# A change to a kernel

A Trainium2 kernel in raw Bass. Each change is traced through the code before it is run; then its result is given, and at the end why.

## The inputs

From the reference program:

~~~python
D_MODEL = 1024
BATCH = 1
SEQ = 512
DEPTH = 2
CHUNK = 64
N_MIXERS = 4
Q_BLOCK = 128
EPS = 1e-6
NEG_INF = -1e30
CONV_WIDTH = 3
MLA_HEADS = 16
MLA_Q_LORA = 256
MLA_KV_LORA = 256
MLA_NOPE = 64
MLA_ROPE = 32
MLA_V = 64
ROPE_THETA = 10000.0
GMLP_BLOCK = 128
GMLP_HALF = 2 * D_MODEL
GMLP_GROUPS = 8
GMLP_GC = GMLP_HALF // GMLP_GROUPS
SWA_WINDOW = 128
WIN_CHUNKS = SWA_WINDOW // CHUNK
WIN_KEYS = WIN_CHUNKS * CHUNK
SWA_Q_HEADS = 16
SWA_KV_HEADS = 4
SWA_GROUP = SWA_Q_HEADS // SWA_KV_HEADS
SWA_HD = 64
REL_BUCKETS = 32
REL_MAX_DIST = 128
FFN_HIDDEN = ((8 * D_MODEL + 3 * 256 - 1) // (3 * 256)) * 256
kernel_name = "hybrid_chunk_causal_interleaved_trunk"
_drawn_inputs = setup_inputs
def setup_inputs(seed: int = 0) -> dict:
    key = jax.random.key(seed)
    ks = iter(jax.random.split(key, 40))
    f32 = jnp.float32
    def w(shape, fan_in):
        return jax.random.normal(next(ks), shape, f32) * fan_in ** -0.5
    def gain(shape):
        return 1.0 + 0.05 * jax.random.normal(next(ks), shape, f32)
    na, nb, ncm, nd = (n_layers_of(m) for m in range(N_MIXERS))
    d = D_MODEL
    return {
        "x": jax.random.normal(next(ks), (BATCH, SEQ, d), f32),
        "norm_mix_g": gain((DEPTH, d)),
        "norm_ffn_g": gain((DEPTH, d)),
        "ffn_w_gate": w((DEPTH, d, FFN_HIDDEN), d),
        "ffn_w_up": w((DEPTH, d, FFN_HIDDEN), d),
        "ffn_w_down": w((DEPTH, FFN_HIDDEN, d), FFN_HIDDEN),
        "final_norm_g": gain((d,)),
        "rel_bias": 0.5 * jax.random.normal(next(ks), (REL_BUCKETS, SWA_Q_HEADS), f32),
        "conv_w_in": w((na, d, 3 * d), d),
        "conv_w": w((na, CONV_WIDTH, d), CONV_WIDTH),
        "conv_w_out": w((na, d, d), d),
        "mla_w_dq": w((nb, d, MLA_Q_LORA), d),
        "mla_q_norm_g": gain((nb, MLA_Q_LORA)),
        "mla_w_uq": w((nb, MLA_Q_LORA, MLA_HEADS * (MLA_NOPE + MLA_ROPE)), MLA_Q_LORA),
        "mla_w_dkv": w((nb, d, MLA_KV_LORA + MLA_ROPE), d),
        "mla_kv_norm_g": gain((nb, MLA_KV_LORA)),
        "mla_w_ukv": w((nb, MLA_KV_LORA, MLA_HEADS * (MLA_NOPE + MLA_V)), MLA_KV_LORA),
        "mla_w_o": w((nb, MLA_HEADS * MLA_V, d), MLA_HEADS * MLA_V),
        "gmlp_w_in": w((ncm, d, 2 * GMLP_HALF), d),
        "gmlp_ln_g": gain((ncm, GMLP_HALF)),
        "gmlp_ln_b": 0.02 * jax.random.normal(next(ks), (ncm, GMLP_HALF), f32),
        "gmlp_w_s": w((ncm, GMLP_GROUPS, GMLP_BLOCK, GMLP_BLOCK), GMLP_BLOCK),
        "gmlp_b_s": gain((ncm, GMLP_GROUPS, GMLP_BLOCK)),
        "gmlp_w_out": w((ncm, GMLP_HALF, d), GMLP_HALF),
        "swa_w_qkv": w((nd, d, (SWA_Q_HEADS + 2 * SWA_KV_HEADS) * SWA_HD), d),
        "swa_sinks": jax.random.normal(next(ks), (nd, SWA_Q_HEADS), f32),
        "swa_w_o": w((nd, SWA_Q_HEADS * SWA_HD, d), SWA_Q_HEADS * SWA_HD),
    }
def setup_inputs(seed=0):
    import zlib
    import numpy as np
    out = dict(_drawn_inputs(seed))
    spreads = {}
    factors = {'mla_q_norm_g': 8.0, 'mla_kv_norm_g': 8.0}
    for name, (base, spread) in spreads.items():
        noise = np.random.default_rng([zlib.crc32(name.encode()), seed]).standard_normal(out[name].shape)
        drawn = base * np.exp(spread * noise) if base else spread * noise
        out[name] = __import__('jax').numpy.asarray(drawn.astype(out[name].dtype))
    for name, factor in factors.items():
        out[name] = (out[name] * factor).astype(out[name].dtype)
    return out
~~~

## The kernel

This version passes the check below. Parts that the changes do not touch are left out, as marked.

~~~python
from contextlib import ExitStack
import concourse.bass as bass
from concourse import mybir
F32 = mybir.dt.float32
F32R = mybir.dt.float32r
ACT = mybir.ActivationFunctionType
ALU = mybir.AluOpType
ds = bass.ds
P = 128
EPS = 1e-6
X_BANK, X_BANKS = 3, 4
STAT_BANK = 7
OPS = 7
X_OF = [0, 1, 2, 3, 5, 4, 6]
def make_plan():
    shape = {
# ... lines 17 to 24 left out
        "last": (6, 1, [0, 1, 2, 3, 0, 1], 4, [2, 3, 0, 1]),
# ... lines 26 to 28 left out
    last, count = {}, {}
    banks = []
    for name, (ub, n, unit_slots, tb, tile_banks) in shape.items():
        plan["unit0"][name] = len(slots)
        plan["tile0"][name] = len(banks)
        for i in range(n):
            for u in range(ub):
                s, v = unit_slots[u], len(slots)
                slots.append(s)
                prev_unit.append(last.get(s))
                count[s] = count.get(s, 0) + 1
                nth.append(count[s])
                last[s] = v
# ... lines 42 to 47 left out
    after, trigger = {}, -1
# ... lines 49 to 54 left out
def trunk_kernel(nc, w, consts, out):
    x_dram = w["x"].rearrange("b s d -> (b s) d")
    out_dram = out.rearrange("b s d -> (b s) d")
    S, D = x_dram.shape
    F = w["ffn_w_gate"].shape[2]
    DC = D // P
# ... lines 61 to 79 left out
                    ("tap0", DC), ("tap1", DC), ("tap2", DC), ("q_norm", LC), ("kv_norm", LC)):
        rows[name] = at
        at += n
    G_ROWS = at
    L_OFF = [P * j * (j + 1) // 2 for j in range(TB)]
    L_COLS = L_OFF[-1] + TB * P
    PT_OFF = {0: 0, 1: 512, 3: 896, 2: 1024}
    with ExitStack() as ctx:
        cursor = [0]
        ARENA = 207 * 1024
        arena = ctx.enter_context(nc.sbuf_tensor("arena", [P, ARENA // 4], F32))
        base = nc.sbuf_base - ARENA
        def place(name, dims, dt, offset=None):
            size = 4
            for n in dims[1:]:
                size *= n
            size = -(-size // 32) * 32
            if offset is None:
                offset = cursor[0]
                cursor[0] += size
            assert offset + size <= ARENA
            return nc.alloc_sbuf_tensor_at(name, dims, dt, offset=base + offset), offset, offset + size
        xT, _, _ = place("xT", [P, DC, S], F32)
        hid_lo, HL, HL_END = place("hid_lo", [P, FC, S], F32R)
        hid_hi, HID, HID_END = place("hid_hi", [P, FC, S], F32R)
        xg_hi, XG, _ = place("xg_hi", [P, DC, S], F32R)
        xg_lo, _, XG_END = place("xg_lo", [P, DC, S], F32R)
        wgt, WH, e = place("wgt", [P, 2, 4, 1024], F32R)
        wgt_hi, wgt_lo, WL = wgt[:, 0], wgt[:, 1], (WH + e) // 2
        raw, RAW, _ = place("raw", [P, 4, 1024], F32)
        inv, INV, _ = place("inv", [P, S], F32)
        sq, SQ, _ = place("sq", [P, S], F32)
        sq_sum, SQ_SUM, _ = place("sq_sum", [P, S], F32)
        ident_t, _, _ = place("ident", [P, P], F32)
        ident = ident_t[:, :]
        mean_r, _, _ = place("mean", [P, P], F32R)
        mean = mean_r[:, :].bitcast(F32)
        sum_hi, _, _ = place("sum_hi", [P, S], F32R, SQ)
        sum_lo, _, _ = place("sum_lo", [P, S], F32R, SQ_SUM)
        gain, _, _ = place("gain", [P, G_ROWS], F32)
        small, _, _ = place("small", [P, 64], F32)
        _, TMP, TMP_END = place("tmp_region", [P, 3848], F32)
        c_r, _, e = place("c_r", [P, S], F32, TMP)
        x_r, _, e = place("x_r", [P, S], F32, e)
        z, _, e = place("z", [P, S + 2], F32, e)
# ... lines 125 to 132 stand in the diff
        pair_raw, _, _ = place("pair_raw", [P, 2, DC, 2 * P], F32, RAW)
        op_w_hi, _, _ = place("op_w_hi", [P, 8, S], F32R, WH)
        op_w_lo, _, _ = place("op_w_lo", [P, 8, S], F32R, WL)
        w_sum, _, e = place("w_sum", [P, 4, S], F32, TMP)
        gate_u2, _, e2 = place("gate_u2", [P, 5, N], F32, e)
        gate, u2 = gate_u2[:, 0:4, :], gate_u2[:, 4, :]
        w_u3, _, e2 = place("w_u3", [P, 2, N], F32, e2)
        s1, _, _ = place("s1", [P, N], F32, WH + OPS * S * 4)
        assert e2 <= TMP_END
        res, _, _ = place("res", [P, S], F32, e)
        h, _, _ = place("h", [P, S], F32, TMP + 3 * S * 4)
        rope_s, _, e = place("rope_s", [P, S], F32, TMP + LC * S * 4)
        k_rope, _, e = place("k_rope", [P, S], F32, e)
        inv_lat, _, e = place("inv_lat", [P, S], F32, e)
        w_rope, _, e = place("w_rope", [P, DC, 2 * ROPE], F32, e)
        assert e <= TMP_END
        lat_square, _, _ = place("lat_square", [P, LC, S], F32, TMP)
        lat_sum_lo, _, e = place("lat_sum_lo", [P, S], F32R, TMP)
        lat_sum_hi, _, _ = place("lat_sum_hi", [P, S], F32R, e)
        lat_eps, _, _ = place("lat_eps", [P, S], F32, SQ)
        lat_mean, _, _ = place("lat_mean", [P, S], F32, SQ_SUM)
        x_nat, _, _ = place("x_nat", [P, TB, D], F32, HID)
        gain_rows, _, _ = place("gain_rows", [P, P], F32, HL)
        LAT = DC
        FREE_HI, FREE_LO = HID + (LAT + 2 * LC) * S * 4, HL + (LAT + 2 * LC) * S * 4
        k_T, _, e = place("k_T", [P, HEADS, S], F32, XG)
        assert e <= XG_END
        q_even, _, _ = place("q_even", [P, PAIRS, S], F32, HID)
        q_odd, _, _ = place("q_odd", [P, PAIRS, S], F32, HL)
        q_Ts = [q_even, q_odd]
        v_nat, _, e = place("v_nat", [P, TB, HEADS * VD], F32, FREE_HI)
        mask, _, e = place("mask", [P, S], F32, e)
        q_sin, _, e = place("q_sin", [P, S], F32, e)
        assert e <= HID_END
        prob, _, e = place("prob", [P, 2, L_COLS], F32, FREE_LO)
        c_kv, _, e2 = place("c_kv", [P, LC, S], F32, e)
        c_q, _, e2 = place("c_q", [P, LC, S], F32, e2)
        q_cos, _, e2 = place("q_cos", [P, S], F32, e2)
        assert e2 <= HL_END
        k_own, _, e2 = place("k_own", [P, S], F32, FREE_LO)
        k_other, _, e2 = place("k_other", [P, S], F32, e2)
        assert e2 <= e
        q_turned, _, _ = place("q_turned", [P, 2, 2, S], F32, TMP)
        prob_T, _, e = place("prob_T", [P, 1, L_COLS], F32, e)
        prob_T2, _, e3 = place("prob_T2", [P, 1, L_COLS], F32, TMP + (5 * S + 8) * 4)
        prob_Ts = [prob_T, prob_T2]
        assert e <= HL_END and e3 <= TMP_END
        o_nat, _, e = place("o_nat", [P, TB, D], F32, XG)
        LW = 2 * P
        ext, _, e = place("ext", [P, 2, 6, LW], F32R, e)
        ext_hi, ext_lo = ext[:, 0], ext[:, 1]
        gain_row, _, e = place("gain_row", [P, LW], F32, e)
        assert e <= XG_END
        o_chunk, _, e = place("o_chunk", [P, 2, S], F32, TMP)
# ... lines 187 to 190 left out
        ps = ctx.enter_context(nc.psum_tensor("ps", [P, 8, 512], F32))
# ... lines 192 to 210 left out
        xg_new, t_new, x_op_split, x_op_done = sem("xg_new"), sem("t_new"), sem("x_op_split"), sem("x_op_done")
        pair_in = [sem("pair_in_gate"), sem("pair_in_up")]
        sum_done, sum_ve, op_hi, op_lo, op_used = sem("sum_done"), sem("sum_ve"), sem("op_hi"), sem("op_lo"), sem("op_used")
        s1_done, s1_read, w_u3_done, c12_done = sem("s1_done"), sem("s1_read"), sem("w_u3_done"), sem("c12_done")
        tail_half = sem("tail_half")
        c11_done, u2_done, u2_full = sem("c11_done"), sem("u2_done"), sem("u2_full")
# ... lines 217 to 233 left out
        def wait(eng, semaphore, value):
            if isinstance(value, int) and value <= 0:
                return
            eng.wait_ge(semaphore, value)
# ... lines 238 to 268 left out
        def source(name, i, u):
            if name == "last":
# ... lines 271 to 316 left out
        def unit_hi(eng, name, i, u):
# ... lines 318 to 320 left out
            if name == "last":
# ... lines 322 to 336 left out
        def unit_lo(eng, name, i, u):
# ... lines 338 to 340 left out
            if name == "last":
# ... lines 342 to 344 left out
            if width == QK:
                nc.vector.tensor_tensor(w_rope[:, :, :], w_rope[:, :, :], gain[:, rows["mix1"]:rows["mix1"] + DC].unsqueeze(2)
                                        .broadcast_to([P, DC, 2 * ROPE]), ALU.mult).then_inc(w_lo, 1)
# ... lines 348 to 360 left out
        def product(acc, wh, wl, xh, xl, first, last):
            nc.tensor.matmul(acc, wh, xh, start=first, stop=False)
            nc.tensor.matmul(acc, wh, xl, start=False, stop=False)
            return nc.tensor.matmul(acc, wl, xh, start=False, stop=last)
# ... lines 365 to 372 left out
        def chunk_products(name, i, u, ks, ready, ready0, bank=None):
            pe = nc.tensor
            v, s, _, _ = unit_numbers(name, i, u)
            if ks[0] == 0:
                if bank is None:
# ... lines 378 to 382 left out
            acc = ps[:, shape[name][4][u] if bank is None else bank, :]
            for k in ks:
# ... lines 385 to 388 left out
                col = slice(k * P, k * P + P)
                ins = product(acc, wgt_hi[:, s, col], wgt_lo[:, s, col], hi[:, k, :], lo[:, k, :],
                              k == 0, k == DC - 1)
            if ks[-1] == DC - 1:
                ins.then_inc(w_used, 1)
        early, late, every = list(range(DC - 1)), [DC - 1], list(range(DC))
        def first_two(name, ready, ready0, norm=None):
            chunk_products(name, 0, 0, early, ready, ready0)
            at = 4 if norm == 2 else 2
            chunk_products(name, 0, 1, early[:at], ready, ready0)
            if norm is not None:
                statistic(norm)
            chunk_products(name, 0, 1, early[at:], ready, ready0)
# ... lines 402 to 440 left out
        def op_no(l, i, par, p):
            return i * (2 * OPS) + (2 * OPS * PAIRS_F * l + OPS * par + p)
# ... lines 443 to 452 left out
        def part_of(par, part):
            b = blocks(par)
            if part == 0:
                return slice(0, 1), b["A11"].unsqueeze(1)
            if part == 1:
                return slice(1, 4), w_sum[:, 0:3, :].rearrange("p n (c m) -> p n c m", m=P)
            if part == 2:
                return slice(5, 6), w_sum[:, 3:4, :].rearrange("p n (c m) -> p n c m", m=P)
            return slice(4, 7, 2), pair_raw[:, par, 1:DC:2, :].rearrange("p c (n m) -> p n c m", m=P)[:, ::-1]
# ... lines 462 to 465 left out
        def make_op_hi(eng, l, i, par, part):
# ... lines 467 to 472 left out
            nc.scalar.activation(four(op_w_hi[:, slots, :]), src, ACT.Copy).then_inc(op_hi, PART_SIZE[part])
        def make_op_lo(eng, l, i, par, part):
            wait(eng, op_hi, op_no(l, i, par, 0) + PART_DONE[part])
            slots, src = part_of(par, part)
            nc.vector.tensor_tensor(four(op_w_lo[:, slots, :]), src, four(op_w_hi[:, slots, :]).bitcast(F32),
# ... lines 478 to 480 left out
        def _(sp):
# ... lines 482 to 492 left out
            def load_group(l, i, par):
                if isinstance(i, int):
                    sp.wait_ge(w_lo, U0[("conv_out", "mla_out")[l]] + 6 + 2 * par)
                else:
                    wait_apart(sp, op_lo, op_no(l, i, par, 0) - OPS)
# ... lines 498 to 507 left out
            for name in shape:
                ub, n = shape[name][0:2]
                if name == "q_up":
                    sp.wait_ge(w_used, U0["latent"] + 2 * LC + 1)
                    sp.wait_ge(k_rope_done, 1)
                    for par in range(2):
                        rows_to = slice(NOPE, P) if par == 0 else slice(0, 2 * ROPE)
                        sp.dma_start(k_T[rows_to, par::2, :],
                                     k_rope[NOPE:P, :].unsqueeze(1).broadcast_to([2 * ROPE, PAIRS, S])).then_inc(k_rope_in, 16)
# ... lines 517 to 547 left out
        def _(pool):
# ... lines 549 to 563 left out
            def add_square(n, m, ready, count):
# ... lines 565 to 570 left out
                nc.gpsimd.tensor_tensor(sq_sum[:, :], sq_sum[:, :], sq[:, :], ALU.add).then_inc(sq_added, 1)
            def weight_sums(l, i, par):
                b = blocks(par)
                done = i * 4 + (4 * PAIRS_F * l + 2 * par)
                free = op_no(l, i, par, 0) - OPS
# ... lines 576 to 579 left out
                nc.gpsimd.tensor_tensor(wide(w_sum, 0), b["A21"], b["A22"], ALU.add).then_inc(sum_done, 1)
# ... lines 581 to 607 left out
            for n, name in ((1, "conv_out"), (2, "down0"), (3, "mla_out"), (4, "down1")):
# ... lines 609 to 616 left out
                else:
                    if n == 4:
                        pool.wait_ge(op_used, op_no(1, PAIRS_F - 1, 1, OPS))
                        pool.dma_start(gain_row[:, :], w["final_norm_g"][D - LW:D].unsqueeze(0).broadcast_to([P, LW])
# ... lines 621 to 627 left out
        def _(sc):
# ... lines 629 to 666 left out
            for m, to in zip(range(X_POOL, DC), (c_r, x_r, y)):
                nc.scalar.activation(to[:, :], xT[:, m, :], ACT.Square).then_inc(sq_other, 1)
# ... lines 669 to 687 left out
            def x_op_hi_of(l, c, step, first, last):
                sc.wait_ge(t_new, DC * 2 * l + 4 * c + (1, 3, 4)[step])
                nc.scalar.activation(x_op_hi[:, c, first:last, :], stage[:, first + 1:last + 1, :],
                                     ACT.Copy).then_inc(x_op_split, 1)
            def out_body(name, i):
                l = int(name == "mla_out")
                for u in range(4):
# ... lines 695 to 697 left out
                    if m > 1:
                        wait(sc, x_op_done, 12 * l + 3 * c)
# ... lines 700 to 718 left out
            def ffn(l, n_root):
                def hidden_hi(q):
                    nc.scalar.activation(hid_hi[:, 2 * q:2 * q + 2, :], hid[:, 2 * q:2 * q + 2, :], ACT.Copy).then_inc(h_hi, 2)
                def copy_u2(g, op0, bank):
                    wait(sc, op_used, op0 + 3)
                    wait(sc, w_u3_done, g)
                    nc.scalar.activation(u2, ps[:, bank, 0:N], ACT.Copy).then_inc(u2_done, 1)
                def group(i, par, first=False):
                    g, op0 = group_no(l, i, par), op_no(l, i, par, 0)
                    nxt = after(l, i, par)
                    wait(sc, op_used, op0 + 1)
                    wait(sc, s1_read, g)
                    if first and par:
                        sc.wait_ge(u2_done, g)
                    nc.scalar.activation(s1[:, :], ps[:, 4 * par, 0:N], ACT.Copy).then_inc(s1_done, 1)
# ... lines 734 to 738 left out
                    for part in range(1, 4):
                        wait(sc, op_used, op0 + USED_BEFORE[part])
# ... lines 741 to 744 left out
                def last_group():
                    i, name = PAIRS_F - 1, f"down{l}"
                    g, op0 = group_no(l, i, 1), op_no(l, i, 1, 0)
                    sc.wait_ge(op_used, op0 + 1)
                    sc.wait_ge(s1_read, g)
                    nc.scalar.activation(s1[:, :], ps[:, 4, 0:N], ACT.Copy).then_inc(s1_done, 1)
                    sc.wait_ge(op_used, op0 + 2)
# ... lines 752 to 759 left out
                    sc.wait_ge(op_used, op0 + 4)
                    unit_hi(sc, name, 0, 1)
                    sc.wait_ge(op_used, op0 + 6)
# ... lines 763 to 765 left out
                    sc.wait_ge(op_used, op0 + OPS)
                    for q in range(5, PAIRS_F - 1):
                        hidden_hi(q)
                    sc.wait_ge(c11_done, g + 1)
# ... lines 770 to 825 left out
            def k_copy(n):
                sc.wait_ge(k_prod, n + 1)
                for par in range(2):
                    own = slice(64 * par, 64 * par + NOPE)
# ... lines 830 to 840 left out
            def nope_copies(pair):
# ... lines 842 to 845 left out
                for par in range(2):
                    own = slice(64 * par, 64 * par + NOPE)
# ... lines 848 to 895 left out
            def down1_body(i, first=False):
                for u in range(8):
                    if i == 2 and u == 7:
                        prepare(sc, unit_hi, "down1", i, u)
                        prepare(sc, unit_hi, "last", 0, 0)
# ... lines 901 to 912 left out
            prepare(sc, unit_hi, "last", 0, 1)
# ... lines 914 to 926 left out
        def _(ve):
# ... lines 928 to 951 left out
            for n, part in enumerate((x_r, y)):
# ... lines 953 to 955 left out
                nc.vector.tensor_tensor(c_r[:, :], c_r[:, :], part[:, :], ALU.add).then_inc(sq_rest, 1)
# ... lines 957 to 960 left out
            nc.vector.tensor_tensor(c_r[:, :], c_r[:, :], sq_sum[:, :], ALU.add).then_inc(sq_rest, 1)
# ... lines 962 to 969 left out
            def conv_body(i, first=False, bank=0):
# ... lines 971 to 973 left out
                nc.vector.tensor_tensor(c_r[:, :], ps[:, bank, :], inv[:, :], ALU.mult).then_inc(tile_free, 1)
                prepare(ve, unit_lo, "conv_in", i, int(first))
                wait(ve, w_used, unit + 2)
                nc.vector.tensor_tensor(x_r[:, :], ps[:, bank + 1, :], inv[:, :], ALU.mult).then_inc(tile_free, 1)
# ... lines 978 to 983 left out
                nc.vector.scalar_tensor_tensor(x_r[:, :], z[:, 1:S + 1], gain[:, ds(i + rows["tap1"], 1)], cv[:, :],
                                               ALU.mult, ALU.add).then_inc(conv_step, 1)
                wait(ve, conv_step, step + 3)
                nc.vector.scalar_tensor_tensor(cv[:, :], z[:, 0:S], gain[:, ds(i + rows["tap0"], 1)], x_r[:, :],
                                               ALU.mult, ALU.add).then_inc(conv_step, 1)
                prepare(ve, unit_lo, "conv_in", i, 1 + int(first))
                wait(ve, w_used, unit + 3)
                nc.vector.tensor_tensor(c_r[:, :], ps[:, bank + 2, :], inv[:, :], ALU.mult).then_inc(tile_free, 1)
# ... lines 992 to 1000 left out
            conv_body(1, bank=X_BANK)
# ... lines 1002 to 1004 left out
            def first_sums(l):
# ... lines 1006 to 1008 left out
                ve.wait_ge(op_lo, op_no(l, 0, 1, 0) - OPS + 4)
                ve.wait_ge(sum_done, done)
                nc.vector.tensor_tensor(wide(w_sum, 0), b["A21"], b["A22"], ALU.add).then_inc(sum_done, 1)
# ... lines 1012 to 1014 left out
            def third_sum(l, i, par):
                b = blocks(par)
                wait(ve, pair_in[par], i * 16 + 16 * (PAIRS_F * l + 1))
                wait(ve, op_lo, op_no(l, i, par, 0) - OPS + 4)
                nc.vector.tensor_tensor(wide(w_sum, 2), b["A11"], b["A21"], ALU.subtract).then_inc(sum_ve, 1)
            def fourth_sum(l, i, par):
                wait(ve, sum_done, i * 4 + (4 * PAIRS_F * l + 2 * par + 2))
                wait(ve, op_lo, op_no(l, i, par, 0) - OPS + 5)
                nc.vector.tensor_tensor(wide(w_sum, 3), blocks(par)["A12"], wide(w_sum, 1), ALU.subtract).then_inc(sum_ve, 1)
            def residual(m, bank, used):
                wait(ve, w_used, used)
                nc.vector.tensor_tensor(chunk(xT, m), ps[:, bank, :], chunk(xT, m), ALU.add).then_inc(tile_free, 1)
            def scaled_residual(l, m, bank, used):
                wait(ve, w_used, used)
                nc.vector.tensor_tensor(res[:, :], ps[:, bank, :], inv[:, :], ALU.mult).then_inc(res_new, 1)
                wait(ve, res_new, m + (DC * l + 1))
                nc.vector.tensor_tensor(chunk(xT, m), res[:, :], chunk(xT, m), ALU.add).then_inc(tile_free, 1)
            def x_op_lo_of(l, c, step, first, last):
                ve.wait_ge(x_op_split, 12 * l + 3 * c + step + 1)
                nc.vector.tensor_tensor(x_op_lo[:, c, first:last, :], stage[:, first + 1:last + 1, :],
                                        x_op_hi[:, c, first:last, :].bitcast(F32), ALU.subtract).then_inc(x_op_done, 1)
            def out_body(name, i):
                l = int(name == "mla_out")
                for u in range(4):
# ... lines 1039 to 1041 left out
                    def weights(m):
                        if 0 <= m < 4:
                            unit_lo(ve, name, 1, m)
                        elif m >= 4:
                            make_op_lo(ve, l, 0, 0, m - 4)
                    def add_square():
                        if m:
# ... lines 1049 to 1051 left out
                            nc.vector.tensor_tensor(sq_sum[:, :], sq_sum[:, :], sq[:, :], ALU.add).then_inc(sq_added, 1)
                    residual(m, u, U0[name] + m + 1)
                    weights(m - 1)
# ... lines 1055 to 1062 left out
                        x_op_lo_of(l, c, 0, 0, 2)
                    else:
                        ve.wait_ge(t_new, t0 + 1)
                        nc.vector.tensor_tensor(stage[:, 3, :], stage[:, 5, :], stage[:, 2, :],
                                                ALU.subtract).then_inc(t_new, 1)
                        nc.vector.tensor_tensor(stage[:, 4, :], stage[:, 5, :], stage[:, 0, :],
                                                ALU.subtract).then_inc(t_new, 1)
                        ve.wait_ge(t_new, t0 + 2)
                        nc.vector.tensor_tensor(stage[:, 7, :], stage[:, 6, :], stage[:, 3, :],
                                                ALU.subtract).then_inc(t_new, 1)
                        x_op_lo_of(l, c, 1, 2, 4)
                        add_square()
                        x_op_lo_of(l, c, 2, 4, 7)
                        if m == DC - 1:
                            weights(m)
            out_body("conv_out", 0)
            out_body("conv_out", 1)
            def ffn(l, n_inv):
                def hidden_lo(q):
                    ve.wait_ge(h_hi, FC * l + 2 * q + 2)
                    nc.vector.tensor_tensor(hid_lo[:, 2 * q:2 * q + 2, :], hid[:, 2 * q:2 * q + 2, :],
                                            hid_hi[:, 2 * q:2 * q + 2, :].bitcast(F32), ALU.subtract).then_inc(h_lo, 2)
                quarters = hid[:, :, :].rearrange("p c (h n) -> p (c h) n", h=2)
                def group(i, par, first=False, last=False):
                    g, op0 = group_no(l, i, par), op_no(l, i, par, 0)
                    nxt = None if last and par else after(l, i, par)
                    then = None if last else after(*nxt)
                    b0 = 4 * par
                    pair = hid[:, ds(i * 2, 2), :].rearrange("p a (h n) -> p (a h) n", h=2)
                    to = pair if par else gate
                    def weights(part):
                        if nxt is not None:
                            make_op_lo(ve, *nxt, part)
                        elif part < 3:
                            unit_lo(ve, f"down{l}", 0, part)
                    early = first and par == 0
                    if early:
                        first_sums(l)
                    weights(0)
                    if nxt is not None:
                        fourth_sum(*nxt)
                    else:
                        for q in range(3):
                            hidden_lo(q)
                    wait(ve, op_used, op0 + 5)
                    wait(ve, s1_done, g + 1)
                    if not par:
                        wait(ve, h_new, i + PAIRS_F * l)
                    if early:
                        nc.vector.tensor_tensor(to[:, 3, 0:P], ps[:, b0 + 1, 0:P], s1[:, 0:P], ALU.add).then_inc(c11_done, 1)
                        nc.vector.tensor_tensor(to[:, 3, P:N], ps[:, b0 + 1, P:N], s1[:, P:N], ALU.add).then_inc(s1_read, 1)
                        nc.vector.tensor_tensor(u2, ps[:, b0 + 1, N:S], s1[:, :], ALU.add).then_inc(u2_done, 1)
                        weights(1)
                    else:
                        nc.vector.tensor_tensor(to[:, 3, :], ps[:, b0 + 1, 0:N], s1[:, :], ALU.add).then_inc(s1_read, 1)
                        weights(1)
                        wait(ve, s1_read, g + 1)
                        nc.vector.tensor_tensor(to[:, 3, :], ps[:, b0 + 1, N:S], to[:, 3, :], ALU.add).then_inc(c11_done, 1)
                    wait(ve, u2_done, g + 1)
                    if not early and not (last and par):
                        nc.vector.tensor_tensor(u2, ps[:, b0, N:S], u2, ALU.add).then_inc(u2_full, 1)
                        wait(ve, u2_full, g - 2 * l)
                    nc.vector.tensor_tensor(w_u3[:, :, :], ps[:, b0 + 2, :].rearrange("p (h n) -> p h n", h=2),
                                            u2.unsqueeze(1).broadcast_to([P, 2, N]), ALU.add).then_inc(w_u3_done, 1)
                    if nxt is None:
                        for q in range(3, 6):
                            hidden_lo(q)
                    else:
                        weights(2)
                    wait(ve, op_used, op0 + 7)
                    wait(ve, w_u3_done, g + 1)
                    if early:
                        ve.wait_ge(s1_read, g + 1)
                    wait(ve, c11_done, g + 1)
                    nc.vector.tensor_tensor(to[:, 2, :], ps[:, b0 + 3, N:S], w_u3[:, 0, :], ALU.add).then_inc(c12_done, 1)
                    nc.vector.tensor_tensor(to[:, 0:2, :], ps[:, b0 + 2:b0 + 4, 0:N],
                                            w_u3[:, 1, :].unsqueeze(1).broadcast_to([P, 2, N]),
                                            ALU.add).then_inc(set_read, 1)
                    weights(3)
                    if then is not None:
                        third_sum(*then)
                    if first and par == 0:
                        ve.wait_ge(inv_ready, n_inv + 1)
                    wait(ve, c12_done, g + 1)
                    wait(ve, set_read, g + 1)
                    if par:
                        wait(ve, act_done, i + (PAIRS_F * l + 1))
                        nc.vector.tensor_tensor(pair, pair, gate, ALU.mult).then_inc(h_new, 1)
                    else:
                        wide_gate = gate.rearrange("p (a h) n -> p a (h n)", a=2)
                        nc.vector.tensor_tensor(wide_gate, wide_gate, inv[:, :].unsqueeze(1).broadcast_to([P, 2, S]),
                                                ALU.mult).then_inc(gate_new, 1)
                for par in range(2):
                    group(0, par, first=True)
                with ve.Fori(1, PAIRS_F - 1) as i:
                    for par in range(2):
                        group(i, par)
                for par in range(2):
                    group(PAIRS_F - 1, par, last=True)
                unit_lo(ve, f"down{l}", 0, 2)
                unit_lo(ve, f"down{l}", 0, 3)
                for q in range(6, PAIRS_F):
                    hidden_lo(q)
            ffn(0, 1)
            def tile_end(u, first):
                return u >= 6 if first else u % 4 == 3
            def down0_body(i, first=False):
                for u in range(8):
                    if tile_end(u, first):
                        t = u % 2 if first else u // 4
# ... lines 1173 to 1189 left out
            def add_squares(k):
                ve.wait_ge(lat_sq, LC * (k + 1))
                nc.vector.tensor_tensor(lat_square[:, 0, :], lat_square[:, 0, :], lat_square[:, 1, :],
                                        ALU.add).then_inc(lat_added, 1)
            def latent_mean(k):
                ve.wait_ge(stat_done, 4 + k)
                nc.vector.scalar_tensor_tensor(lat_mean[:, :], ps[:, STAT_BANK, :], float(D // LORA), lat_eps[:, :], ALU.mult,
                                               ALU.add).then_inc(ms_done, 1)
# ... lines 1198 to 1212 left out
            nc.vector.tensor_scalar(lat_eps[:, :], ps[:, STAT_BANK, :], EPS, EPS, ALU.add, ALU.mult).then_inc(lat_eps_done, 1)
# ... lines 1214 to 1224 left out
            halves = [(slice(n * N, (n + 1) * N), (NOPE, 0)[n]) for n in range(2)]
# ... lines 1226 to 1240 left out
            nc.vector.tensor_tensor(k_rope[NOPE:P, :], k_rope[NOPE:P, :], rope_s[NOPE:P, :], ALU.add).then_inc(rope_step, 1)
# ... lines 1242 to 1262 left out
            def rotate(g):
# ... lines 1264 to 1271 left out
                acc = ps[:, q_bank(g, 0), :]
                nc.vector.tensor_tensor(q_turned[:, g % 2, 0, :], acc, q_cos[:, :], ALU.mult)
                nc.vector.tensor_tensor(q_turned[:, g % 2, 1, :], acc, q_sin[:, :], ALU.mult).then_inc(q_rot, 1)
            def row_low(hd, ns=(0, 1, 2, 3)):
# ... lines 1276 to 1278 left out
                for n in ns:
# ... lines 1280 to 1283 left out
                    bank, col = {3: (0, 0), 1: (2, 0), 2: (1, 0), 0: (1, 384)}[j]
                    ins = nc.vector.tensor_tensor_reduce(
                        prob[:, par, L_OFF[j]:L_OFF[j] + W], ps[:, bank, col:col + W], mask[:, S - W:S],
                        -SCALE, 3.0e38, ALU.add, ALU.min, low[:, par, j:j + 1])
                    if n != 2:
                        ins.then_inc(s_read, 1)
            def factors(hd, ns=(0, 1)):
                par = hd % 2
                for n in ns:
# ... lines 1293 to 1296 left out
                    two = slice(js[1], js[0] + 1, 2)
# ... lines 1298 to 1338 left out
            def copy_out(m, bank):
                wait(ve, out_turned, m + 1)
                nc.vector.tensor_copy(o_nat[:, :, ds(m * P, P)],
                                      ps[:, bank, :].rearrange("p (t f) -> p t f", t=TB)).then_inc(out_nat, 1)
            def down1_body(i, first=False):
                for u in range(8):
# ... lines 1345 to 1348 left out
                    if i == 2 and u == 7:
                        prepare(ve, unit_lo, "down1", i, u)
                        prepare(ve, unit_lo, "last", 0, 0)
# ... lines 1352 to 1361 left out
            prepare(ve, unit_lo, "last", 0, 1)
            spread = res[:, :].rearrange("p (t f) -> p t f", t=TB)
            nc.vector.tensor_tensor(spread, inv[:, :].rearrange("p (t f) -> p t f", t=TB),
                                    ident.unsqueeze(1).broadcast_to([P, TB, P]), ALU.mult).then_inc(inv_spread, 1)
# ... lines 1366 to 1374 left out
            nc.vector.tensor_scalar(part_c, part_sum, 1.0 / D, EPS, ALU.mult, ALU.add).then_inc(part_done, 1)
            for t in range(TB):
# ... lines 1377 to 1380 left out
                if t in (1, 2):
                    nc.vector.scalar_tensor_tensor(tail, ps[:, shape["last"][4][t], LW:2 * LW], inv_col[:, t:t + 1], tail,
                                                   ALU.mult, ALU.add).then_inc(tail_half, 1)
                    ve.wait_ge(tail_half, t)
                nc.vector.scalar_tensor_tensor(tail, ps[:, shape["last"][4][t], 0:LW], inv_col[:, t:t + 1], tail,
                                               ALU.mult, ALU.add).then_inc(x_last, 1)
# ... lines 1387 to 1396 left out
        def _(pe):
# ... lines 1398 to 1434 left out
            def down_unit(name, i, u):
# ... lines 1436 to 1442 left out
                for k in range(n):
# ... lines 1444 to 1446 left out
                    col = slice(k * P, k * P + P)
                    ins = product(ps[:, t, :], wgt_hi[:, s, col], wgt_lo[:, s, col], hid_hi[:, c, :],
                                  hid_lo[:, c, :], c == 0, c == FC - 1)
                ins.then_inc(w_used, 1)
            def front(u, k):
                return ps[:, shape["conv_in"][4][u], :], slice(k * P, k * P + P)
            def hi_of_x(u, k):
                acc, col = front(u, k)
                nc.tensor.matmul(acc, wgt_hi[:, u, col], xg_hi[:, k, :], start=k == 0, stop=False)
            def lo_of_weights(u, k):
                acc, col = front(u, k)
                nc.tensor.matmul(acc, wgt_lo[:, u, col], xg_hi[:, k, :], start=False, stop=False)
            def lo_of_x(u, k):
                acc, col = front(u, k)
                nc.tensor.matmul(acc, wgt_hi[:, u, col], xg_lo[:, k, :], start=False, stop=False)
# ... lines 1462 to 1470 left out
                pe.wait_ge(x_hi, k + 1)
                hi_of_x(0, k)
                lo_of_weights(0, k)
                if k == 1:
                    pe.wait_ge(x_lo, 2)
                    lo_of_x(0, 1)
            for k in (2, 3):
                pe.wait_ge(x_lo, k + 1)
                lo_of_x(0, k)
            turn_x(4)
            turn_x(5)
            pe.wait_ge(front_hi, 2)
            for k in (0, 1):
                hi_of_x(1, k)
                lo_of_x(1, k)
            pe.wait_ge(front_lo, 2)
            for k in (0, 1):
                lo_of_weights(1, k)
            turn_x(6)
            chunk_products("conv_in", 0, 1, every[2:3], x_lo, 0)
            turn_x(7)
            chunk_products("conv_in", 0, 1, every[3:4], x_lo, 0)
            for k in every[4:]:
                chunk_products("conv_in", 0, 0, [k], x_lo, 0)
                chunk_products("conv_in", 0, 1, [k], x_lo, 0)
            pe.wait_ge(gain_in, 16 * 5)
            pe.wait_ge(gain_ready, 1)
            turn_gains(G_ROWS)
            chunk_products("conv_in", 0, 2, every, x_lo, 0)
            pe.wait_ge(gain_ready, 2)
            pe.wait_ge(sum_hi_done, 1)
            pe.wait_ge(sum_lo_done, 1)
            mean_of_parts(sum_hi, sum_lo)
            for u in range(3):
                chunk_products("conv_in", 1, u, every, x_lo, 0, bank=X_BANK + u)
            later_bodies("conv_in", x_lo, 0, 2)
            wide_phase("conv_out", y_lo, 0)
            def seven_product(l, i, par, p, ks, first=False, last=False):
                bank, half = ((0, 0), (2, 0), (1, 1) if first else (0, 0), (2, 1), (1, 0), (3, 1), (3, 0))[p]
                g = group_no(l, i, par)
                if ks[0] == 0:
                    wait(pe, op_lo, op_no(l, i, par, 0) + READY[p])
                    if p == 0:
                        wait(pe, set_read, g - 1)
                    if p == 2 and not first:
                        wait(pe, s1_done, g + 1)
# ... lines 1517 to 1526 stand in the diff
                    ins.then_inc(op_used, 1)
                    return
                if p == 2 and last:
                    for k in ks:
                        wh = op_w_hi[:, p, k * P:(k + 1) * P]
                        nc.tensor.matmul(acc, wh, x_op_hi[:, k, x, :], start=False, stop=False, skip_group_check=True)
                        nc.tensor.matmul(acc, wh, x_op_lo[:, k, x, :], start=False, stop=False, skip_group_check=True)
                        ins = nc.tensor.matmul(acc, op_w_lo[:, p, k * P:(k + 1) * P], x_op_hi[:, k, x, :], start=False,
                                               stop=k == DC // 2 - 1, skip_group_check=True)
# ... lines 1536 to 1544 stand in the diff
                                               stop=k == DC // 2 - 1, skip_group_check=True)
                    ins.then_inc(op_used, 1)
                    return
                for k in ks:
                    if first:
                        pe.wait_ge(x_op_done, 12 * l + 3 * k + (1, 1, 2, 2, 3, 3, 3)[p])
                    col = slice(k * P, (k + 1) * P)
                    ins = product(acc, op_w_hi[:, p, col], op_w_lo[:, p, col], x_op_hi[:, k, x, :], x_op_lo[:, k, x, :],
                                  k == 0, k == DC // 2 - 1)
                if ks[-1] == DC // 2 - 1:
                    ins.then_inc(op_used, 1)
            def seven_phase(l, norm):
                tile0 = T0[("conv_out", "mla_out")[l]] + 4
                quarters = list(range(DC // 2))
                pe.wait_ge(tile_free, tile0 + 1)
                seven_product(l, 0, 0, 0, quarters, True)
                pe.wait_ge(tile_free, tile0 + 3)
                seven_product(l, 0, 0, 1, quarters, True)
                seven_product(l, 0, 0, 2, quarters[:3], True)
                seven_product(l, 0, 0, 3, quarters[:3], True)
                seven_product(l, 0, 0, 2, quarters[3:], True)
                seven_product(l, 0, 0, 3, quarters[3:], True)
                statistic(norm)
                pe.wait_ge(tile_free, tile0 + 4)
                for p in range(4, OPS):
                    seven_product(l, 0, 0, p, quarters, True)
                for p in range(OPS):
                    if p == 5:
                        pe.wait_ge(inv_ready, ROOT[norm] + 1)
                    seven_product(l, 0, 1, p, quarters)
                with pe.Fori(1, PAIRS_F - 1) as i:
                    for par in range(2):
                        for p in range(OPS):
                            seven_product(l, i, par, p, quarters)
                for par in range(2):
                    for p in range(OPS):
                        seven_product(l, PAIRS_F - 1, par, p, quarters, last=par == 1)
                pe.wait_ge(set_read, group_no(l, PAIRS_F - 1, 0) + 1)
            seven_phase(0, 1)
            for u in range(8):
                down_unit("down0", 0, u)
            with pe.Fori(1, 4) as i:
                for t in range(2):
                    down_tile("down0", i, t)
            def latent_statistic(k):
                pe.wait_ge(lat_added, k + 1)
                pe.wait_ge(inv_ready, 3 + k)
                if k:
                    pe.wait_ge(sum_hi_done, 3)
                    pe.wait_ge(sum_lo_done, 3)
                    mean_of_parts(lat_sum_hi, lat_sum_lo)
                else:
                    mean_rows(lat_square[:, 0, :])
            def rope_tile():
                tile_wait(pe, "latent", 0, LC)
                pe.wait_ge(w_lo, U0["latent"] + LC + 1)
                for k in range(DC):
                    for n in range(2):
                        p0, tok = (NOPE, 0)[n], slice(n * N, (n + 1) * N)
# ... lines 1604 to 1614 left out
            def q_tile(g, t):
# ... lines 1616 to 1626 left out
                for c in range(LC):
                    at = 3 * c + (2, 0, 1)[t]
                    col = slice(at * P, (at + 1) * P)
                    ins = product(ps[:, q_bank(g, t), :], wgt_hi[:, s, col], wgt_lo[:, s, col], lat(hid_hi, LC + c),
                                  lat(hid_lo, LC + c), c == 0, c == LC - 1)
                ins.then_inc(w_used if t == 2 else q_prod, 1)
            def logits(hd):
# ... lines 1634 to 1636 left out
                for n, js in enumerate(((3,), (1,), (2, 0))):
                    if hd:
                        pe.wait_ge(s_read, 3 * (hd - 1) + n + 1)
                    for j in js:
                        W = (j + 1) * P
                        bank, col = {3: (0, 0), 1: (2, 0), 2: (1, 0), 0: (1, 384)}[j]
                        ins = nc.tensor.matmul(ps[:, bank, col:col + W], q_Ts[hd % 2][:, hd // 2, j * P:(j + 1) * P],
# ... lines 1644 to 1646 left out
            for half in range(2):
                units = [U0["kv_up"] + 2 * half + n for n in range(2)]
                slot = plan["slots"][units[0]]
                for pair in range(4):
# ... lines 1651 to 1661 left out
                    for c in range(LC):
                        if n_k == 0:
                            pe.wait_ge(lat_lo, c + 1)
                        col = (2 * c + pair % 2) * P
                        wh, wl = (part[:, s, col:col + P] for part in (wgt_hi, wgt_lo))
                        ins = product(ps[:, n_k % 4, :], wh, wl, lat(hid_hi, c), lat(hid_lo, c), c == 0, c == LC - 1)
# ... lines 1668 to 1671 left out
                for b in range(TB):
# ... lines 1673 to 1677 left out
                    tok = slice(b * P, (b + 1) * P)
                    for c in range(LC):
                        vh, vl = (part[:, slot:slot + 2, 512 + c * 256:768 + c * 256] for part in (wgt_hi, wgt_lo))
                        acc = ps[:, 4 + n_v % 3, :].rearrange("p (s n) -> p s n", s=2)
                        nc.tensor.matmul(acc, lat(hid_hi, c)[:, tok], vh, start=c == 0, stop=False)
                        nc.tensor.matmul(acc, lat(hid_hi, c)[:, tok], vl, start=False, stop=False)
                        ins = nc.tensor.matmul(acc, lat(hid_lo, c)[:, tok], vh, start=False, stop=c == LC - 1)
# ... lines 1685 to 1689 left out
            def turn(hd):
# ... lines 1691 to 1694 left out
                for bs in ((0,), (2,), (1, 3)):
                    for b in bs:
                        bank, col = {0: (3, 0), 2: (5, 0), 1: (4, 0), 3: (4, 384)}[b]
                        for j in range(b, TB):
                            ins = nc.tensor.transpose(ps[:, bank, col + (j - b) * P:col + (j - b + 1) * P],
# ... lines 1700 to 1742 left out
            def mla_out_products(u, ks):
                pe.wait_ge(o_lo, ks[-1] + 1)
                chunk_products("mla_out", 0, u, ks, o_lo, 0)
# ... lines 1746 to 1783 left out
            for t in range(TB):
                tok = slice(t * P, (t + 1) * P)
                tile_wait(pe, "last", 0, t)
                both = ps[:, shape["last"][4][t], :].rearrange("p (h m) -> p h m", h=2)
                for c in range(FC) if t in (1, 2) else ():
                    nc.tensor.matmul(both, hid_hi[:, c, tok], last_both(c), start=c == 0, stop=False)
                    if t == 1 and c == 3 * FC // 4:
                        turn_rest()
                for c in range(FC) if t in (1, 2) else ():
                    ins = nc.tensor.matmul(both[:, 0, :], hid_lo[:, c, tok], last_chunk(wgt_hi, ext_hi, c), start=False,
                                           stop=c == FC - 1)
                for c in range(FC) if t in (0, 3) else ():
                    if t == 0 and c in [c0 for c0, _ in LAST]:
                        pe.wait_ge(w_lo, U0["last"] + [c0 for c0, _ in LAST].index(c) + 1)
                    ins = product(ps[:, shape["last"][4][t], 0:LW], hid_hi[:, c, tok], hid_lo[:, c, tok],
# ... lines 1799 to 1837 left out
~~~

## The check

Each version is built for the chip and then run in the instruction-level simulator with its race detector on. The run must end, and the outputs must be finite and agree with the reference within bounds. A version can fail by a data race, a semaphore race, a deadlock, NaN or inf, wrong values, a read of memory that it has not written, or a refusal by the build. The simulator fills memory that was never written with NaN and refuses most reads of bytes that still belong to an earlier tile. The race detector takes semaphore waits and drains, with what follows from them, as order. Queue order serves between TensorE's matmuls and transposes, except in the row-tile case below; on another engine it does not order a compute instruction's write after an earlier compute instruction's read, whatever the distance. It also counts as data races, when nothing orders them, two engines on one PSUM bank and 32-partition quadrant, reads included; two matmuls from different row tiles of one tiling mode into one bank and quadrant; and two Pool instructions in which different Q7 cores both read or both write the same 16 partitions, the cores being counted from each operand's start partition. A wait on an engine's compute instruction covers its earlier compute instructions. Most reads of SBUF or PSUM bytes last written under another tensor's name are refused, padding included.

## Change 1, to the kernel above

~~~diff
--- before.py
+++ after.py
@@ -125,8 +125,8 @@
         cv, _, e = place("cv", [P, S], F32, e)
         y, _, e = place("y", [P, S], F32, e)
         N = S // 2
-        x_op, _, e = place("x_op", [P, 2, DC // 2, OPS, N], F32R, XG_END - 8 * DC // 2 * OPS * N)
-        x_op_hi, x_op_lo = x_op[:, 0], x_op[:, 1]
+        x_op, _, e = place("x_op", [P, DC // 2, OPS, 2, N], F32R, XG_END - 8 * DC // 2 * OPS * N)
+        x_op_hi, x_op_lo = x_op[:, :, :, 0, :], x_op[:, :, :, 1, :]
         assert e == XG_END
         stage, _, _ = place("stage", [P, OPS + 1, N], F32, HL + DC * S * 4)
         hid, _, _ = place("hid", [P, FC, S], F32, HL)
@@ -1517,10 +1517,10 @@
                 acc = ps[:, 4 * par + bank, half * N:half * N + N]
                 x = X_OF[p]
                 if p == 4 and not first:
-                    both = ps[:, 4 * par + bank, :].rearrange("p (h n) -> p h n", h=2)
+                    both = ps[:, 4 * par + bank, :]
                     for k in ks:
-                        nc.tensor.matmul(both, op_w_hi[:, p, k * P:(k + 1) * P], x_op[:, :, k, x, :],
-                                         start=k == 0, stop=False)
+                        nc.tensor.matmul(both, op_w_hi[:, p, k * P:(k + 1) * P],
+                                         x_op[:, k, x, :, :].rearrange("p h n -> p (h n)"), start=k == 0, stop=False)
                     for k in ks:
                         ins = nc.tensor.matmul(acc, op_w_lo[:, p, k * P:(k + 1) * P], x_op_hi[:, k, x, :],
                                                start=False, stop=k == DC // 2 - 1)
@@ -1536,9 +1536,10 @@
                     ins.then_inc(op_used, 1)
                     return
                 if p == 2 and not first:
-                    both = ps[:, 4 * par + bank, :].rearrange("p (h n) -> p h n", h=2)
+                    both = ps[:, 4 * par + bank, :]
                     for k in ks:
-                        nc.tensor.matmul(both, op_w_hi[:, p, k * P:(k + 1) * P], x_op[:, :, k, x, :], start=False, stop=False,
+                        nc.tensor.matmul(both, op_w_hi[:, p, k * P:(k + 1) * P],
+                                         x_op[:, k, x, :, :].rearrange("p h n -> p (h n)"), start=False, stop=False,
                                          skip_group_check=True)
                     for k in ks:
                         ins = nc.tensor.matmul(acc, op_w_lo[:, p, k * P:(k + 1) * P], x_op_hi[:, k, x, :], start=False,
~~~

### Trace

**Step 1. Hunks in order.**
- Hunk 1: `x_op` goes from `[P, 2, DC // 2, OPS, N]` to `[P, DC // 2, OPS, 2, N]` at the same offset. `x_op_hi` and `x_op_lo` become views with the part index next to last.
- Hunk 2: in `seven_product`, the `p == 4 and not first` branch takes `both` as a flat PSUM bank `4 * par + bank` and the moving operand as `x_op[:, k, x, :, :]`, flattened.
- Hunk 3: the same for the `p == 2 and not first` branch, with `start=False`.

No semaphore, wait or increment changes.

**Step 2. Size and extent.** DC = 8, OPS = 7, N = 256. Old bytes per partition: 2·4·7·256·4 = 57344. New: 4·7·2·256·4 = 57344. The offset subtracts 8·8//2·7·256 = 57344, so `assert e == XG_END` still holds. `FFN_HIDDEN` is 2816, so FC = 22 and `hid_hi` has 45056 bytes. The XG pair has 32768, so `x_op` begins 24576 bytes before `HID_END`, which is `hid_hi` chunk 10. The union of bytes is the same as before.

**Step 3. Where parts land.** Before, hi filled bytes 0..28672 (hid_hi 10..21 and 4096 bytes of XG), and lo filled the rest of XG. Now chunk k fills 14336·k..14336·(k+1), each x slot being 1024 bytes of hi then 1024 of lo. ScalarE therefore writes into all of XG, and VectorE now writes into `hid_hi` 10..21 too. The aliases have to be checked with these new writers.

**Step 4. Write coverage.** For each c, hi is written by `x_op_hi[:, c, first:last, :]` from `stage[:, first + 1:last + 1, :]`, with ranges (0,2), (2,4), (4,7) shown on the VectorE side. Shapes are [128,2,256], [128,2,256], [128,3,256] on both sides. The step between slots is 512 elements in the destination and 256 in `stage`; both are ordinary free dims. Slots 0..6 are covered in both parts for c = 0..3. Everything is written under the name `x_op`, as before.

**Step 5. Do hi and lo writes touch each other?** In c = 0, hi of slot 0 is elements 0..255 and lo is 256..511; slot 1 is 512..767 and 768..1023. The ScalarE write of slots 2..3 starts at element 1024, while a VectorE write of lo slots 0..1 ends at 1023. Even the spans of the accesses are apart. Within the same step, VectorE waits `x_op_split` for 12l+3c+step+1, so the hi write precedes. Its read `x_op_hi[:, c, first:last, :].bitcast(F32)` has the same 4-byte element size and sees the right data.

**Step 6. PE reads in the first group.** With `first`, PE waits `x_op_done` at 12l+3k+(1,1,2,2,3,3,3)[p]. X_OF gives x = 0,1,2,3,5,4,6. For k = 0: p = 0 and 1 read slots 0, 1 after step 0; p = 2 and 3 read slots 2, 3 after step 1; p = 4..6 read slots 5, 4, 6 after step 2. For k = 3 the last value is 12l+12. Each slot lies wholly inside one step's write, so no later write reaches it. Later groups reuse the complete `x_op`, and PE has already waited for every step.

**Step 7. Does a new lo write by VectorE follow old reads in `hid_hi`?** For l = 1, `v_nat` starts at HID + 24576 and runs to 40960; `mask` and `q_sin` take 40960..45056. `mask` is read by VectorE in `row_low` and `q_sin` in `rotate`. Those bytes are `x_op` 20480..24576, inside c = 1. VectorE's queue does not order its lo write after its own read. But that write waits `x_op_split`; ScalarE raised it only after `sc.wait_ge(t_new, ...)`, an increment of a later VectorE compute instruction, and a wait on an engine's compute instruction covers its earlier compute instructions. The order closes through ScalarE. `v_nat` serves the attention products; `residual` waits `w_used` of mla_out, an increment behind them on PE.

**Step 8. ScalarE's new writes in XG.** For l = 0, PE read `xg_hi` and `xg_lo` in conv_in. ScalarE waits `t_new`, which VectorE raises behind `residual` and its `w_used` wait for conv_out; the PE increment lies after all conv_in products. For l = 1, `k_T` is read by PE in `logits`, again before mla_out. Its ScalarE copies and SP's `k_rope_in` transfer feed those reads. The actual PE waits on that transfer are left out, but the old layout overwrote the same XG bytes from c = 0 on.

**Step 9. Inputs of conv_out and mla_out.** The line that picks their operands (382) is left out. If they lie below chunk 10 of `hid_hi`, nothing overlaps; `stage` starting at chunk 8 of `hid_lo` agrees with this. No printed line places them inside `x_op`, whose writing starts at the first residual while later out units still run.

**Step 10. Reuse after the group.** `hidden_hi(q)` writes chunks 2q, 2q+1. In the last group q = 5..9 (chunks 10..19) sit after `sc.wait_ge(op_used, op0 + OPS)`, so all seven products have read `x_op`. Lower q writes chunks 0..9, outside it. `gain_row` in XG is loaded after `op_used` reaches `op_no(1, PAIRS_F - 1, 1, OPS)`. `ext` is written around down1 `i == 2`, later still. The dead time depends on the whole of `x_op`, not on its halves.

**Step 11. The new matmul operands.** `x_op[:, k, x, :, :]` is [128, 2, 256] with steps 256 and 1, so `(h n)` merges into one run of 512. The old moving operand was two runs 7168 elements apart. The output is 512 fp32, 2048 bytes, exactly one bank, and 512 is the permitted moving width. F32R dtypes match the stationary operand, and all partitions start at 0.

**Step 12. Values.** Old `both` put h = 0 (hi) in columns 0..255 and h = 1 (lo) in 256..511. The flat form sends element 0..255 (hi) and 256..511 (lo) to the same columns. For p = 4, bank 1, the first matmul has `start=True` over the same whole bank; for p = 2, bank 0, `start=False` on both halves. Then `acc` (half 0) gets wl·xh as before. For i = 0 par = 1, a loop trip, and i = 10 par = 0 the arithmetic is identical. At i = 10 par = 1, `p == 2 and last` uses only the hi and lo views, with [128,256] contiguous slices.

**Step 13. Weighing.** The change is a permutation of one buffer, applied at its printed writers and readers alike. The riskiest new access is VectorE's lo write over `mask` and `q_sin`, closed by `ve.wait_ge(x_op_split, 12 * l + 3 * c + step + 1)` together with ScalarE's `t_new` wait. What remains is unprinted users of the region. The forecast is that it passes.

Verdict before the run: it passes the check (chance of passing: 91 in 100).

### Result

The version passed the check. It also gave the right result on a Trainium2 chip.

## Why change 1 passed

A near version was refused by the build:

~~~text
AssertionError: Matmult output 0 (ps): the access pattern [[4096, 128], [0, 2], [1, 256]] ([step, count] pairs, steps in elements) names some elements more than once. No semaphore wait can go between two writes of one instruction, and bass does not define which of them stays (an accumulating DMA loses additions). Name each element once, or split the instruction into several, each waiting for the one before to complete.
  line 1387, in trunk_kernel: @block.tensor
  line 1550, in _: seven_phase(0, 1)
  line 1527, in seven_phase: seven_product(l, 0, 0, 0, quarters, True)
  line 1519, in seven_product: ins = nc.tensor.matmul(twice, op_w_hi[:, p, k * P:(k + 1) * P], x_op[:, k, x, :, :],
~~~

From that version to this one:

~~~diff
--- before.py
+++ after.py
@@ -1109,9 +1109,18 @@
                     if not par:
                         wait(ve, h_new, i + PAIRS_F * l)
-                    nc.vector.tensor_tensor(to[:, 3, :], ps[:, b0 + 1, 0:N], s1[:, :], ALU.add).then_inc(s1_read, 1)
                     if early:
+                        nc.vector.tensor_tensor(to[:, 3, 0:P], ps[:, b0 + 1, 0:P], s1[:, 0:P], ALU.add).then_inc(c11_done, 1)
+                        nc.vector.tensor_tensor(to[:, 3, P:N], ps[:, b0 + 1, P:N], s1[:, P:N], ALU.add).then_inc(s1_read, 1)
                         nc.vector.tensor_tensor(u2, ps[:, b0 + 1, N:S], s1[:, :], ALU.add).then_inc(u2_done, 1)
-                    weights(1)
+                        weights(1)
+                    else:
+                        nc.vector.tensor_tensor(to[:, 3, :], ps[:, b0 + 1, 0:N], s1[:, :], ALU.add).then_inc(s1_read, 1)
+                        weights(1)
+                        wait(ve, s1_read, g + 1)
+                        nc.vector.tensor_tensor(to[:, 3, :], ps[:, b0 + 1, N:S], to[:, 3, :], ALU.add).then_inc(c11_done, 1)
                     wait(ve, u2_done, g + 1)
+                    if not early and not (last and par):
+                        nc.vector.tensor_tensor(u2, ps[:, b0, N:S], u2, ALU.add).then_inc(u2_full, 1)
+                        wait(ve, u2_full, g - 2 * l)
                     nc.vector.tensor_tensor(w_u3[:, :, :], ps[:, b0 + 2, :].rearrange("p (h n) -> p h n", h=2),
                                             u2.unsqueeze(1).broadcast_to([P, 2, N]), ALU.add).then_inc(w_u3_done, 1)
@@ -1507,16 +1516,41 @@
                         wait(pe, s1_done, g + 1)
                 acc = ps[:, 4 * par + bank, half * N:half * N + N]
-                twice = acc.unsqueeze(1).broadcast_to([P, 2, N])
                 x = X_OF[p]
-                over = p == 2 and not first
-                if first:
+                if p == 4 and not first:
+                    both = ps[:, 4 * par + bank, :]
                     for k in ks:
+                        nc.tensor.matmul(both, op_w_hi[:, p, k * P:(k + 1) * P],
+                                         x_op[:, k, x, :, :].rearrange("p h n -> p (h n)"), start=k == 0, stop=False)
+                    for k in ks:
+                        ins = nc.tensor.matmul(acc, op_w_lo[:, p, k * P:(k + 1) * P], x_op_hi[:, k, x, :],
+                                               start=False, stop=k == DC // 2 - 1)
+                    ins.then_inc(op_used, 1)
+                    return
+                if p == 2 and last:
+                    for k in ks:
+                        wh = op_w_hi[:, p, k * P:(k + 1) * P]
+                        nc.tensor.matmul(acc, wh, x_op_hi[:, k, x, :], start=False, stop=False, skip_group_check=True)
+                        nc.tensor.matmul(acc, wh, x_op_lo[:, k, x, :], start=False, stop=False, skip_group_check=True)
+                        ins = nc.tensor.matmul(acc, op_w_lo[:, p, k * P:(k + 1) * P], x_op_hi[:, k, x, :], start=False,
+                                               stop=k == DC // 2 - 1, skip_group_check=True)
+                    ins.then_inc(op_used, 1)
+                    return
+                if p == 2 and not first:
+                    both = ps[:, 4 * par + bank, :]
+                    for k in ks:
+                        nc.tensor.matmul(both, op_w_hi[:, p, k * P:(k + 1) * P],
+                                         x_op[:, k, x, :, :].rearrange("p h n -> p (h n)"), start=False, stop=False,
+                                         skip_group_check=True)
+                    for k in ks:
+                        ins = nc.tensor.matmul(acc, op_w_lo[:, p, k * P:(k + 1) * P], x_op_hi[:, k, x, :], start=False,
+                                               stop=k == DC // 2 - 1, skip_group_check=True)
+                    ins.then_inc(op_used, 1)
+                    return
+                for k in ks:
+                    if first:
                         pe.wait_ge(x_op_done, 12 * l + 3 * k + (1, 1, 2, 2, 3, 3, 3)[p])
-                for k in ks:
-                    nc.tensor.matmul(acc, op_w_lo[:, p, k * P:(k + 1) * P], x_op_hi[:, k, x, :],
-                                     start=k == 0 and not over, stop=False, skip_group_check=True)
-                for k in ks:
-                    ins = nc.tensor.matmul(twice, op_w_hi[:, p, k * P:(k + 1) * P], x_op[:, k, x, :, :],
-                                           start=False, stop=k == DC // 2 - 1, skip_group_check=True)
+                    col = slice(k * P, (k + 1) * P)
+                    ins = product(acc, op_w_hi[:, p, col], op_w_lo[:, p, col], x_op_hi[:, k, x, :], x_op_lo[:, k, x, :],
+                                  k == 0, k == DC // 2 - 1)
                 if ks[-1] == DC // 2 - 1:
                     ins.then_inc(op_used, 1)
~~~

The change only reorders one buffer, so it could break most easily where TensorE reads hi and lo as one operand. In `[P, DC // 2, OPS, 2, N]`, the slice `x_op[:, k, x, :, :].rearrange("p h n -> p (h n)")` has steps 256 and 1 and merges into one run of 512. `both = ps[:, 4 * par + bank, :]` names 512 distinct fp32 columns, one full bank. Hi lands in columns 0 to 255 and lo in 256 to 511, as under the old layout.

The near version already read `x_op[:, k, x, :, :]`, but wrote it to `twice = acc.unsqueeze(1).broadcast_to([P, 2, N])`. The build printed that output as `[0, 2], [1, 256]`: step 0, each of 256 columns named twice. The rule comes from the message: one instruction may not write an element more than once.

Keeping the halves in separate columns needs a later sum. VectorE makes it with `ps[:, b0 + 1, N:S], to[:, 3, :]` for p = 4 and `ps[:, b0, N:S], u2` for p = 2. Where no such addition follows, the `first` and `p == 2 and last` paths accumulate all three products into `acc`.

The trace in hindsight. The forecast was right. Steps 11 and 12 decided it: one 512-element run, one bank, same columns. Step 3 is false in "ScalarE therefore writes into all of XG": XG is 32 runs of 1024 bytes, and the hi view takes 16 of them, VectorE's lo view the other 16. The other numbers recount correctly: 57344, 14336, 20480 to 24576, 7168.

Steps 8 and 9 rested on left-out lines: the waits on `k_rope_in`, and the place of the out units' operands. Step 10 assumed when `ext` is written. Step 8 did not test `o_nat`, which also lies in XG. The passing run found no race in these. Step 12 did not follow the lo half to the VectorE additions; the change leaves them alone.

To carry over. When hi and lo parts are made adjacent so that one matmul streams both, check that the merged operand keeps the part order, that the output names each PSUM column once within one bank, and that a later addition folds the halves. Since the parts' writers now reach other bytes, check each writer against the tensors aliased there.
